# A change to a kernel

A Trainium2 kernel in raw Bass. Each change is traced through the code before it is run; then its result is given, and at the end why.

## The inputs

From the reference program:

~~~python
D_MODEL = 1024
BATCH = 1
SEQ = 256
DEPTH = 1
D_MIX = D_MODEL
D_CONV = D_MIX // 2
CONV_GROUPS = 8
D_GLA = D_MIX - D_CONV
GLA_HEADS = 4
HEAD_V = D_GLA // GLA_HEADS
HEAD_K = HEAD_V // 2
D_GLA_K = GLA_HEADS * HEAD_K
GATE_RANK = 16
GATE_NORMALIZER = 16.0
CHUNK = 64
D_FF = 2816
CONV_WIDTH = 3
EPS = 1e-6
SPLIT_SIZES = (D_CONV, D_CONV, D_CONV,
               D_GLA_K, D_GLA_K, D_GLA, D_GLA,
               GATE_RANK, GATE_RANK)
D_IN = sum(SPLIT_SIZES)
QBLK = 128
P_DIM = 256
MLA_HEADS = 8
Q_LORA = 256
KV_LORA = 128
NOPE_D = 64
ROPE_D = 32
V_D = 64
ROPE_THETA = 10000.0
ML_HEADS = 4
ML_HD = 128
ML_W = ML_HEADS * ML_HD
CONV_K = 4
MIX_W = MLA_HEADS * V_D + ML_W
IN_W = Q_LORA + KV_LORA + ROPE_D + ML_W + ML_W + ML_HEADS + ML_HEADS
N_GROUPS = 4
EXPERTS_PER_GROUP = 8
N_EXPERTS = N_GROUPS * EXPERTS_PER_GROUP
TOP_K = 2
D_EXPERT = 256
MOE_BLK = 128
_drawn_inputs = setup_inputs
def setup_inputs(seed=0):
    out = dict(first_inputs(seed))
    for name, value in second_inputs(seed + 1).items():
        if name != "x":
            out[name + "_2"] = value
    return out
def setup_inputs(seed=0):
    import zlib
    import numpy as np
    out = dict(_drawn_inputs(seed))
    spreads = {}
    factors = {'gate_bias_fwd': 2.871,
     'gate_bias_bwd': 2.804,
     'q_norm_g_2': 8.0,
     'kv_norm_g_2': 7.984,
     'conv_b_2': 3.882,
     'b_igate_2': 64.0,
     'mh_norm_g_2': 13.791,
     'ml_skip_2': 24.863,
     'b_router_group_2': 64.0,
     'b_router_expert_2': 42.057,
     'norm_ple_g_2': 64.0,
     'norm_ffn_g_2': 6.189}
    for name, (base, spread) in spreads.items():
        noise = np.random.default_rng([zlib.crc32(name.encode()), seed]).standard_normal(out[name].shape)
        drawn = base * np.exp(spread * noise) if base else spread * noise
        out[name] = jnp.asarray(drawn.astype(out[name].dtype))
    for name, factor in factors.items():
        out[name] = (out[name] * factor).astype(out[name].dtype)
    return out
~~~

## The kernel

This version passes the check below. Parts that the changes do not touch are left out, as marked.

~~~python
from contextlib import ExitStack
import numpy as np
import concourse.bass as bass
from concourse import mybir
F32 = mybir.dt.float32
F32R = mybir.dt.float32r
BF16 = mybir.dt.bfloat16
I32 = mybir.dt.int32
ALU = mybir.AluOpType
ACT = mybir.ActivationFunctionType
AX = mybir.AxisListType.X
P = 128
SEQ = 256
TB = SEQ // P
D = 1024
KD = D // P
# ... lines 17 to 23 left out
NT = D_FF // P
NPAIR = NT // 2
# ... lines 26 to 34 left out
N_EXP, N_GRP, EPG, F_EXP = 32, 4, 8, 256
COLS = 4
# ... lines 37 to 39 left out
UPC, DNC = 4, 2
CPG = UPC + DNC
NCHUNK = NGRP8 * CPG
UNIT = 4096
# ... lines 44 to 49 left out
        ("conv_b_2", 4), ("mh_norm_g_2", 4), ("ml_skip_2", 4), ("norm_ffn_g_2", 8), ("norm_ple_g_2", 8))
def build(nc, a, out):
    with ExitStack() as ctx:
        sems = {}
# ... lines 54 to 60 stand in the diff
            "pe_route": (("oT_done", 2), ("hmT_done", 2), ("pT_done", 1), ("y2_done", 2), ("logits_done", 2), ("rank_done", 1),
# ... lines 62 to 68 stand in the diff
                         ("skip_ready", 4), ("e_ready", 6), ("pT_ready", 1)),
            "dve_mix1": (("z_ready", 2), ("rest_half", 1), ("cum_ready", 1), ("qk_ready", 6), ("PT_ready", 4),
                         ("m_ready", 2), ("conv_a", 9), ("ya_ready", 1), ("oms_ready", 1), ("on_ready", 2),
# ... lines 72 to 84 left out
        def at(name, n):
            return n + shared[name][1] if name in shared else n
        def sig(name):
            name = shared[name][0] if name in shared else name
            if name not in sems:
                sems[name] = ctx.enter_context(nc.semaphore(name))
            return sems[name]
        def sb(name, shape, dt=F32):
            return ctx.enter_context(nc.sbuf_tensor(name, shape, dt))
        ps = ctx.enter_context(nc.psum_tensor("ps", [P, 8, 512], F32))
        x_tok = sb("x_tok", [P, TB, D])
        hh_at = -(-nc.sbuf_base // 32) * 32
# ... lines 97 to 103 left out
        junk = sb("junk", [P, D])
        gbc_at = -(-nc.sbuf_base // 32) * 32
        gbc = sb("gbc", [P, D])
        ident = sb("ident", [P, P])
        ones = sb("ones", [P, P])
        zb_at = -(-nc.sbuf_base // 32) * 32
        zb = sb("zb", [P, 512], BF16)
# ... lines 111 to 118 left out
        arena_at = -(-nc.sbuf_base // 32) * 32
        NAR = 19072 - (arena_at // 4 + 19072) % 8
# ... lines 121 to 124 left out
        def rounded(name, base, word, n):
            return nc.alloc_sbuf_tensor_at(name, [P, n], F32R, offset=base + 4 * word).ap()
# ... lines 127 to 137 left out
        def v3(t, a_):
            return t.rearrange("p (a b) -> p a b", a=a_)
# ... lines 140 to 157 left out
        Q_IN = off[0]
# ... lines 159 to 168 left out
        gup = take(256)
        rmask = take(512)
        kot = cum.rearrange("p d t -> p (d t)").rearrange("p (b d j c) -> p b d j c", b=2, d=2, j=2)
# ... lines 172 to 178 stand in the diff
        wr = v3(take(288), KD)
        brt = take(36)
        bif = take(8)
# ... lines 182 to 195 left out
        frow3 = hh[0:44, TB * D:TB * D + 3 * P].rearrange("r (t c) -> r t c", t=3)
        FRONT = NAR - 4 * UNIT
# ... lines 198 to 203 left out
        KEEP = off[0]
        assert (arena_at // 4 + KEEP) % 8 == 0
        w_up_parts = rounded("w_up_parts", arena_at, KEEP, 8192).rearrange("p (c part k n) -> p c part k n", c=4, part=2, k=KD)
        w_up_hl = [w_up_parts[:, :, part] for part in range(2)]
        uact_hl = [v4(t, 2, 2) for t in split_pair("uact", arena_at, KEEP + 8192, 1024)]
        hT_hl = [v3(t, KD) for t in split_pair("hT", W_at, 0, 2048)]
        w_dn_hl = [v3(t, 2) for t in split_pair("w_down", W_at, UNIT, 2048)]
        last_dn = [[t[:, 2 * i].rearrange("p k n -> p (k n)") for i in range(2)] for t in w_up_hl]
# ... lines 212 to 323 left out
        RAW = (2, 3, 0, 5)
        HIGH = (1, 4)
        PANEL_DONE = (("k_done", 1), ("v_done", 2), ("gc_done", 2), ("gv_done", 2), ("gb_done", 2), ("go_done", 2), ("y_done", 2))
        dense_low = [rounded(f"dense_low{s}", W_at, s * UNIT, UNIT) for s in RAW]
# ... lines 328 to 354 left out
        def panel_hl(n):
            return [t.rearrange("p (k n) -> p k n", k=KD) for t in (dense_high[n % 2], dense_low[n % 4])]
# ... lines 357 to 580 left out
        def _(act):
# ... lines 582 to 587 left out
            def norm(r, halves=range(TB)):
                for b in halves:
                    if r == 0:
                        act.wait_ge(sig(f"x{b}_landed"), 16)
                    else:
                        act.wait_ge(sig("x_ready"), 2 * (r - 1) + b + 1)
                    link(act.activation(junk[:], x_tok[:, b, :], ACT.Square, scale=D ** -0.5,
# ... lines 595 to 599 left out
            def hand_over(r, b):
                n = 2 * r + b
                for h in range(2):
                    if h == 0:
                        act.wait_ge(sig("y_done"), n + 1)
                    else:
                        act.wait_ge(sig("yg_ready"), 2 * n + 1)
                    act.activation(junk[:, 512 * h:512 * h + 512], ps[:, 4 + 2 * b + h, :], ACT.Square, scale=D ** -0.5,
                                   accum_out=stat[:, 60 + h:61 + h]).then_inc(sig("ysq_ready"), 1)
# ... lines 609 to 616 stand in the diff
                    act.activation(junk[:, 512 * h:512 * h + 512], x_tok[:, b, 512 * h:512 * h + 512], ACT.Square, scale=D ** -0.5,
                                   accum_out=stat[:, 62 + h:63 + h]).then_inc(sig("xhsq_ready"), 1)
                act.wait_ge(sig("xms_ready"), n + 1)
                act.activation(stat[:, c + 2:c + 3], stat[:, c:c + 1], ACT.Sqrt).then_inc(sig("std_ready"), 1)
                act.wait_ge(sig("rstd_ready"), n + 1)
                act.mul(hn[:, b, 512:D], x_tok[:, b, 512:D], stat[:, c + 2:c + 3]).then_inc(sig("hn_half"), 1)
            def round_h(j):
                b, h = divmod(j, 2)
                act.wait_ge(sig("hT_ready"), 4 + j + 1)
                o = (slice(None), slice(4 * h, 4 * h + 4), slice(b * P, b * P + P))
                act.copy(hT_hl[0][o], hT[o]).then_inc(sig("hT_high"), 1)
# ... lines 628 to 630 left out
            for j in range(4):
                b, h = divmod(j, 2)
                act.wait_ge(sig("hT_ready"), j + 1)
                o = (slice(None), slice(4 * h, 4 * h + 4), slice(b * P, b * P + P))
                act.copy(h1[0][o], hT[o]).then_inc(sig("h1_high"), 1)
            def round_panel(n, chunks=range(4)):
# ... lines 637 to 639 left out
                for c in chunks:
                    act.copy(piece(panel_hl(n)[0], n, c), piece(panel(n), n, c)).then_inc(sig("dense_high"), 1)
            round_panel(0)
            act.wait_ge(sig("lr_done"), at("lr_done", 1))
            act.copy(lr[0:48], ps[0:48, 2, 0:SEQ]).then_inc(sig("lr_ready"), 1)
# ... lines 645 to 652 left out
            act.copy(kT, ps[:, 6, :]).then_inc(sig("k_ready"), 1)
            round_panel(2)
            for b in range(TB):
                act.wait_ge(sig("v_done"), at("v_done", b + 1))
                act.copy(v_tok[:, b, :], ps[:, (7, 2)[b], :]).then_inc(sig("v_ready"), 1)
# ... lines 658 to 664 left out
            for h in range(2):
                act.wait_ge(sig("gc_done"), at("gc_done", h + 1))
                act.copy(gcT[:, 2 * h:2 * h + 2, :], ps[:, 3 + h, :]).then_inc(sig("gc_ready"), 1)
            round_panel(4)
            for b in range(TB):
                act.wait_ge(sig("kot_done"), at("kot_done", b + 1))
                act.copy(kot[:, b], ps[:, b, :]).then_inc(sig("kot_ready"), 1)
            round_panel(5)
            for h in range(2):
                act.wait_ge(sig("gb_done"), at("gb_done", h + 1))
                act.copy(gbT[:, 2 * h:2 * h + 2, :], ps[:, 2 + h, :]).then_inc(sig("gb_ready"), 1)
            round_panel(6, (0, 1))
            act.wait_ge(sig("o_done"), at("o_done", 2))
            act.activation(osq, ps[:, 6:8, :], ACT.Square).then_inc(sig("osq_ready"), 1)
            act.wait_ge(sig("ya_ready"), at("ya_ready", 1))
            act.copy(y1[0][:, 0:4, :], yT[:, 0:4, :]).then_inc(sig("y1_high"), 1)
            act.wait_ge(sig("oms_ready"), at("oms_ready", 1))
            act.activation(stat[:, 28:36], stat[:, 20:28], ACT.Sqrt, scale=1.0 / P, bias=epsc[:]).then_inc(sig("ostd_ready"), 1)
            round_panel(6, (2, 3))
            for h in range(2):
                act.wait_ge(sig("go_done"), at("go_done", h + 1))
                act.activation(sgo[:, 2 * h:2 * h + 2, :], ps[:, 4 + h, :], ACT.Silu).then_inc(sig("sgo_ready"), 1)
            act.activation(small[:, 45:46], epsc[:], ACT.Sqrt).then_inc(sig("table_ready"), 1)
            act.dma_start(gbc[:], a["norm_mix_post"][0:1, :].broadcast_to([P, D])).then_inc(sig("gbc_landed"), 16)
            round_panel(7, (0, 1))
            for b in range(TB):
                act.wait_ge(sig("yb_ready"), at("yb_ready", b + 1))
                o = (slice(None), slice(4, 8), slice(b * P, b * P + P))
                act.copy(y1[0][o], yT[o]).then_inc(sig("y1_high"), 1)
            round_panel(7, (2, 3))
            def split_up(p, q, h, chunks=range(4)):
                act.wait_ge(sig(f"up_landed{q}"), h * 32 + 32)
                for c in chunks:
                    i, g = divmod(c, 2)
# ... lines 699 to 710 stand in the diff
                act.wait_ge(sig("up_used"), p * 4 + 4)
                act.wait_ge(sig("cw_ready"), p + 1)
                if not (isinstance(p, int) and p == 0):
                    act.wait_ge(sig("uact_ready"), p)
                for g, c in ((0, cgt[q]), (1, cvt[q])):
                    for i in range(2):
                        w = cwp[q][:, 6 * g + 3 * i + 1:6 * g + 3 * i + 2]
                        act.activation(c[:, i, :], ps[:, 2 * q + i, 256 * g:256 * g + 256], ACT.Copy,
                                       scale=w).then_inc(sig("centre_done"), 1)
                act.wait_ge(sig(f"down_landed{q}"), h * 16 + 16)
                for i in range(2):
                    if not (isinstance(p, int) and p == 0):
                        act.wait_ge(sig("down_used"), p * 2 + i)
                    act.copy(w_dn_hl[0][:, i], DN[q][:, i]).then_inc(sig("down_high"), 1)
                act.wait_ge(sig("tap_done"), p * 8 + 9)
# ... lines 726 to 734 stand in the diff
            conv_mlp(NPAIR - 2, 1, NPAIR // 2 - 1)
            p = NPAIR - 1
# ... lines 737 to 749 stand in the diff
                act.copy(uact_hl[0][:, 0, i], uact[0][:, i]).then_inc(sig("uact_high"), 1)
            act.activation(small[:, 46:47], epsc[:], ACT.Sqrt).then_inc(sig("table_ready"), 1)
            for b in range(TB):
                hand_over(1, b)
            for j in range(4):
                b, h = divmod(j, 2)
                act.wait_ge(sig("hT_ready"), 8 + j + 1)
                o = (slice(None), slice(4 * h, 4 * h + 4), slice(b * P, b * P + P))
                act.copy(h1[0][o], hT[o]).then_inc(sig("hT_high"), 1)
            act.wait_ge(sig("xm_landed"), 16)
            for c in range(4):
                act.copy(proj_high[:, c], PAN[0][:, :, c * P:c * P + P]).then_inc(sig("dense_high"), 1)
            def round_out(parts):
                for h, q in parts:
# ... lines 764 to 766 left out
                    act.copy(wo_part(h, q), PAN[4 + h][:, 2 * q:2 * q + 2, :]).then_inc(sig("dense_high"), 1)
# ... lines 768 to 780 left out
            for h in range(2):
                act.wait_ge(sig("xm_done"), at("xm_done", h + 1))
                for c in (2 * h, 2 * h + 1):
                    act.copy(proj_high[:, c], PAN[1][:, :, c * P:c * P + P]).then_inc(sig("dense_high"), 1)
                act.copy(xmT[:, 2 * h:2 * h + 2, 3:259], v3(ps[:, 6 + h, :], 2)).then_inc(sig("xm_ready"), 1)
# ... lines 786 to 797 left out
            for hp in range(4):
                act.wait_ge(sig("ka_done"), at("ka_done", hp + 1))
                act.copy(kTa[0:64, 2 * hp:2 * hp + 2, :], v3(ps[0:64, 4 + hp, :], 2)).then_inc(sig("kn_ready"), 1)
            for b in range(TB):
                act.wait_ge(sig("v2_done"), at("v2_done", b + 1))
                act.copy(v2[:, b, :, 0:VD], v3(ps[:, b, :], A_HEADS)).then_inc(sig("v2_ready"), 1)
            round_out(WO_PARTS[5:6])
            for h in range(2):
                act.wait_ge(sig("mq_done"), at("mq_done", h + 1))
                act.copy(mqT[:, 2 * h:2 * h + 2, :], v3(ps[:, 2 + h, :], 2)).then_inc(sig("mq_ready"), 1)
# ... lines 808 to 816 left out
            for b in range(TB):
                act.wait_ge(sig("mv_done"), at("mv_done", b + 1))
                act.copy(vext[:, b, :, 0:128], v3(ps[:, 4 + b, :], 4)).then_inc(sig("mv_ready"), 1)
            act.wait_ge(sig("nt_done"), at("nt_done", 1))
            act.wait_ge(sig("sel_built"), 5)
            for r in (0, 64):
                act.copy(nm[r:r + A_HEADS], ps[r:r + A_HEADS, 7, 0:256]).then_inc(sig("nm_high"), 1)
# ... lines 824 to 829 left out
            for b in range(TB):
                act.wait_ge(sig("oT_done"), at("oT_done", b + 1))
                act.copy(h1[0][:, 0:4, b * P:(b + 1) * P], v3(ps[:, b, :], 4)).then_inc(sig("y1_high"), 1)
# ... lines 833 to 835 left out
            for b in range(TB):
                act.wait_ge(sig("ym_ready"), at("ym_ready", b + 1))
                act.copy(h1[0][:, 4:8, b * P:(b + 1) * P], hT[:, 4:8, b * P:(b + 1) * P]).then_inc(sig("y1_high"), 1)
            act.wait_ge(sig("pT_done"), at("pT_done", 1))
            act.copy(pT, v3(ps[:, 0, :], 2)).then_inc(sig("pT_ready"), 1)
# ... lines 841 to 850 left out
            for name in ("sg_ready", "ypa_ready", "ypb_ready", "aT_ready"):
                act.sem_inc(sig(name), 1)
            def act_step(n):
# ... lines 854 to 856 left out
                act.copy(aT, v3(ps[:, 3, 0:256], 2)).then_inc(sig("aT_ready"), 1)
                act.wait_ge(sig("downw_used"), n * DNC + 2 * DNC)
                act.copy(Yp[:, 1, :], ps[:, 2, :]).then_inc(sig("ypb_ready"), 1)
                act.copy(Yp[:, 0, :], ps[:, 3, :]).then_inc(sig("ypa_ready"), 1)
# ... lines 861 to 867 left out
            def last_weight():
                act.wait_ge(sig("moe_done"), 2)
                act.dma_start(gbc[:], a["final_norm_g_2"].rearrange("(a n) -> a n", a=1).broadcast_to([P, D])).then_inc(sig("gbc_landed"), 16)
            def round_gate(pieces):
                for n in pieces:
# ... lines 873 to 875 left out
                    act.copy(wpg_high[h][:, 2 * q:2 * q + 2, :], wpg[h][:, 2 * q:2 * q + 2, :]).then_inc(sig("dense_high"), 1)
            def round_hp(js):
                for j in js:
                    b, h = divmod(j, 2)
                    o = (slice(None), slice(4 * h, 4 * h + 4), slice(b * P, b * P + P))
                    act.wait_ge(sig("hT_ready"), 4 * 4 + j + 1)
                    act.copy(hpT[0][o], hT[o]).then_inc(sig("y1_high"), 1)
# ... lines 883 to 893 left out
            def squares_ple(b):
                act.wait_ge(sig("x_ready"), 2 * 3 + b + 1)
# ... lines 896 to 902 left out
            for b in range(TB):
                act.wait_ge(sig("moe_done"), b + 1)
                act.copy(x_tok[:, b, 512:D], ps[:, 5 + 2 * b, :]).then_inc(sig("xs_ready"), 1)
# ... lines 906 to 926 left out
        def _(dve):
# ... lines 928 to 940 left out
            for j in range(4):
                b, h = divmod(j, 2)
                dve.wait_ge(sig("hT_done"), j + 1)
                dve.tensor_tensor(hT[:, 4 * h:4 * h + 4, b * P:(b + 1) * P], ps[:, j, :].rearrange("p (k t) -> p k t", k=4),
                                  par_c("norm_mix_pre", 4 * h, 4).unsqueeze(2).broadcast_to([P, 4, P]),
                                  ALU.mult).then_inc(sig("hT_ready"), 1)
# ... lines 947 to 951 left out
            def turn_out(r, gain, j):
                b, h = divmod(j, 2)
                bank = (j, j + 2 * b)[r == 2]
                dve.wait_ge(sig("hT_done"), 4 * r + j + 1)
                dve.tensor_tensor(hT[:, 4 * h:4 * h + 4, b * P:(b + 1) * P], v3(ps[:, bank, :], 4),
                                  par_c(gain, 4 * h, 4).unsqueeze(2).broadcast_to([P, 4, P]), ALU.mult).then_inc(sig("hT_ready"), 1)
            def hand_over(r, gain):
                dve.wait_ge(sig("gbc_landed"), 16 * (r + 1))
                for b in range(TB):
                    n = 2 * r + b
                    dve.wait_ge(sig("y_done"), n + 1)
                    for h in (1, 0):
                        if h == 0:
                            dve.wait_ge(sig("ysq_ready"), 2 * n + 1)
                        dve.tensor_tensor(hn[:, b, 512 * h:512 * h + 512], ps[:, 4 + 2 * b + h, :], gbc[:, 512 * h:512 * h + 512],
                                          ALU.mult).then_inc(sig("yg_ready"), 1)
# ... lines 968 to 974 stand in the diff
                    dve.wait_ge(sig("ystd_ready"), n + 1)
                    link(dve.reciprocal(ry, ry))
                    dve.wait_ge(sig("yg_ready"), 2 * n + 2)
# ... lines 978 to 980 left out
                    dve.wait_ge(sig("xh_ready"), 2 * n + 2)
                    dve.sem_inc(sig("x_ready"), 1)
                    c = 4 * (r + 1) + b
# ... lines 984 to 998 stand in the diff
                dve.wait_ge(sig("hT_high"), j + 1)
                dve.tensor_tensor(hT_hl[1][o], hT[o], hT_hl[0][o].bitcast(F32), ALU.subtract).then_inc(sig("hT_low"), 1)
            for j in range(4):
                b, h = divmod(j, 2)
# ... lines 1003 to 1005 left out
            def remainder(n, chunks=range(4)):
                for c in chunks:
                    dve.wait_ge(sig("dense_high"), 4 * n + c + 1)
                    dve.tensor_tensor(piece(panel_hl(n)[1], n, c), piece(panel(n), n, c),
                                      piece(panel_hl(n)[0], n, c).bitcast(F32), ALU.subtract).then_inc(sig("dense_low"), 1)
            remainder(0)
            remainder(1)
            for d, name in enumerate(("gate_bias_fwd", "gate_bias_bwd")):
                dve.wait_ge(sig("pre_done"), at("pre_done", d + 1))
                dve.tensor_tensor(v3(zz[:, d, :], 2), v3(ps[:, 4 + d, :], 2),
                                  par_c(name, 0, 2).unsqueeze(2).broadcast_to([P, 2, SEQ]), ALU.add).then_inc(sig("z_ready"), 1)
# ... lines 1017 to 1031 left out
            dve.sem_inc(sig("rest_ready"), 1)
# ... lines 1033 to 1057 left out
            for k in range(3):
# ... lines 1059 to 1070 left out
                dve.sem_inc(sig("S_ready"), 1)
# ... lines 1072 to 1088 left out
            dve.wait_ge(sig("osq_ready"), at("osq_ready", 1))
            dve.tensor_reduce(stat[:, 20:28], v3(osq.rearrange("p a t -> p (a t)"), 8), AX, ALU.add).then_inc(sig("oms_ready"), 1)
            dve.wait_ge(sig("y1_high"), 1)
            dve.tensor_tensor(y1[1][:, 0:4, :], yT[:, 0:4, :], y1[0][:, 0:4, :].bitcast(F32), ALU.subtract).then_inc(sig("y1_low"), 1)
            dve.wait_ge(sig("ostd_ready"), at("ostd_ready", 1))
            link(dve.reciprocal(stat[:, 28:36], stat[:, 28:36]))
            for b in range(TB):
                dve.tensor_tensor(on[:, b, :].rearrange("p (j h c) -> p h j c", j=2, h=2), o_ps(b),
                                  v4(stat[:, 28:36], 2, 2)[:, :, b, :].unsqueeze(3).broadcast_to([P, 2, 2, P]),
                                  ALU.mult).then_inc(sig("on_ready"), 1)
            remainder(6, (2, 3))
            dve.wait_ge(sig("sgo_ready"), at("sgo_ready", 2))
            for b in range(TB):
                dve.wait_ge(sig("onT_done"), at("onT_done", b + 1))
# ... lines 1103 to 1105 left out
            for b in range(TB):
                o = (slice(None), slice(4, 8), slice(b * P, b * P + P))
                dve.wait_ge(sig("y1_high"), b + 2)
                dve.tensor_tensor(y1[1][o], yT[o], y1[0][o].bitcast(F32), ALU.subtract).then_inc(sig("y1_low"), 1)
            remainder(7, (2, 3))
            def split_up(p, q, chunks=range(4)):
                for c in chunks:
                    i, g = divmod(c, 2)
# ... lines 1114 to 1123 stand in the diff
                if not (isinstance(p, int) and p == 0):
                    dve.wait_ge(sig("tap_done"), p * 8 + 1)
                dve.tensor_copy(cwp[q], cw[:, bass.ds(p * 12, 12)]).then_inc(sig("cw_ready"), 1)
                dve.wait_ge(sig("centre_done"), p * 4 + 4)
                dve.wait_ge(sig("cw_ready"), p + 1)
                for side in range(2):
                    for g, c in ((0, cgt[q]), (1, cvt[q])):
                        for i in range(2):
                            w = cwp[q][:, 6 * g + 3 * i + 2 * side:6 * g + 3 * i + 2 * side + 1]
                            u = ps[:, 2 * q + i, 256 * g:256 * g + 256]
                            if side == 0:
                                o, s = c[:, i, 1:256], u[:, 0:255]
                            else:
                                o, s = c[:, i, 0:255], u[:, 1:256]
                            dve.scalar_tensor_tensor(o, s, w, o, ALU.mult, ALU.add).then_inc(sig("tap_done"), 1)
                    dve.wait_ge(sig("tap_done"), p * 8 + 5 + 4 * side)
                for i in range(2):
                    dve.wait_ge(sig("down_high"), p * 2 + i + 1)
                    dve.tensor_tensor(w_dn_hl[1][:, i], DN[q][:, i], w_dn_hl[0][:, i].bitcast(F32),
                                      ALU.subtract).then_inc(sig("down_low"), 1)
                dve.wait_ge(sig("gact_ready"), p + 1)
                dve.tensor_tensor(uact[q], gact[q], cvt[q], ALU.mult).then_inc(sig("uact_ready"), 1)
                dve.wait_ge(sig("uact_ready"), p + 2)
                dve.wait_ge(sig("uact_high"), p + 1)
                dve.tensor_tensor(uact_hl[1][:, q], uact[q], uact_hl[0][:, q].bitcast(F32), ALU.subtract)\
                   .then_inc(sig("uact_low"), 1)
# ... lines 1150 to 1156 stand in the diff
                conv_mlp(i * 2 + 2, 0, i + 1)
            conv_mlp(NPAIR - 2, 1, NPAIR // 2 - 1)
            p = NPAIR - 1
# ... lines 1160 to 1168 stand in the diff
                        w = cwp[0][:, 6 * g + 3 * i + 2 * side:6 * g + 3 * i + 2 * side + 1]
                        u = ps[:, i, 256 * g:256 * g + 256]
                        if side == 0:
                            o, s = c[:, i, 1:256], u[:, 0:255]
                        else:
# ... lines 1174 to 1179 stand in the diff
                dve.wait_ge(sig("uact_high"), p + 1 + i)
                dve.tensor_tensor(uact_hl[1][:, 0, i], uact[0][:, i], uact_hl[0][:, 0, i].bitcast(F32), ALU.subtract)\
                   .then_inc(sig("uact_low"), 1)
            hand_over(1, "norm_mix_g_2")
            for j in range(4):
                b, h = divmod(j, 2)
                o = (slice(None), slice(4 * h, 4 * h + 4), slice(b * P, b * P + P))
                dve.wait_ge(sig("hT_high"), 4 + j + 1)
                dve.tensor_tensor(h1[1][o], hT[o], h1[0][o].bitcast(F32), ALU.subtract).then_inc(sig("hT_low"), 1)
            def lower_xm(c):
                o = (slice(None), slice(None), slice(c * P, c * P + P))
                dve.wait_ge(sig("dense_high"), 32 + c + 1)
                dve.tensor_tensor(xm_low[o], PAN[0][o], proj_high[:, c].bitcast(F32), ALU.subtract).then_inc(sig("dense_low"), 1)
# ... lines 1193 to 1200 left out
            each = quarter.unsqueeze(1).broadcast_to([P, TB, 2, ROPE // 2])
            link(dve.tensor_copy(ptk, pos.bitcast(I32)))
            link(dve.tensor_tensor(ang, ptk.unsqueeze(2).unsqueeze(3).broadcast_to([P, TB, 2, ROPE // 2]),
                                   invf.unsqueeze(1).unsqueeze(1).broadcast_to([P, TB, 2, ROPE // 2]), ALU.mult))
# ... lines 1205 to 1210 left out
            dve.sem_inc(sig("ang_ready"), 1)
# ... lines 1212 to 1232 left out
            for n, op in ((0, ALU.subtract), (1, ALU.add)):
                dve.tensor_tensor(krt.rearrange("p b (d n c) -> p b d n c", d=2, n=2)[:, :, :, n, :],
                                  kro[0][:, :, n:n + 1, :].broadcast_to([P] + half),
                                  kro[1][:, :, n:n + 1, :].broadcast_to([P] + half), op).then_inc(sig("gk_ready"), 1)
# ... lines 1237 to 1284 left out
            dve.sem_inc(sig("warg_all"), 1)
# ... lines 1286 to 1334 left out
                dve.tensor_tensor(h1[1][o], src, h1[0][o].bitcast(F32), ALU.subtract).then_inc(sig("y1_low"), 1)
# ... lines 1336 to 1502 left out
                    dve.tensor_tensor(hpT[1][o], hT[o], hpT[0][o].bitcast(F32), ALU.subtract).then_inc(sig("y1_low"), 1)
# ... lines 1504 to 1511 left out
                dve.tensor_copy(x_tok[:, b, 0:512], ps[:, 4 + 2 * b, :]).then_inc(sig("x_ready"), 1)
# ... lines 1513 to 1541 left out
        def _(pe):
            def keep_busy(bank, n):
                for _ in range(n):
                    pe.matmul(ps[:, bank, :], zb[:, 0:P], zb[:], start=True, stop=True, skip_group_check=True)
# ... lines 1546 to 1555 left out
            def turn_h(r, b):
                for h in range(2):
                    j = 2 * b + h
                    bank = (j, j + 2 * b)[r == 2]
                    if h == 0:
                        pe.wait_ge(sig("hn_ready"), 2 * r + b + 1)
                    else:
                        pe.wait_ge(sig("hn_half"), 2 * (r - 1) + b + 1)
                    for k in range(4):
                        last = pe.transpose(ps[:, bank, k * P:(k + 1) * P], hn[:, b, (4 * h + k) * P:(4 * h + k + 1) * P], ident[:])
                    last.then_inc(sig("hT_done"), 1)
            def product(o, lhs, rhs, first, last_k):
                pe.matmul(o, lhs[0], rhs[0], start=first, stop=False, skip_group_check=True)
                pe.matmul(o, lhs[0], rhs[1], start=False, stop=False, skip_group_check=True)
                return pe.matmul(o, lhs[1], rhs[0], start=False, stop=last_k, skip_group_check=True)
            def project_T(n, tile, bank, signal):
                for i in range(2):
                    pe.wait_ge(sig("dense_low"), 4 * n + tile + i + 1)
# ... lines 1574 to 1584 left out
            pe.wait_ge(sig("hT_ready"), 4)
# ... lines 1586 to 1600 left out
            for b in range(TB):
                for k in range(KD):
                    pe.wait_ge(sig("dense_low"), 4 + k // 2 + 1)
# ... lines 1604 to 1648 left out
            for b in range(TB):
                for h in range(HEADS):
                    j, hh = divmod(h, 2)
                    o = 256 * b + P * j
                    pe.matmul(ps[:, 6 + hh, o:o + P], PT[:, b, h, :], v_tok[:, b, h * P:(h + 1) * P],
                              start=(j == 0), stop=False, skip_group_check=True)
                for c in (2 * b, 2 * b + 1):
                    r = 64 * (c % 2)
                    for d in range(2):
# ... lines 1658 to 1660 left out
                        for h in range(HEADS):
                            j, hh = divmod(h, 2)
                            o = 256 * b + P * j
                            last = pe.matmul(ps[r:r + 64, 6 + hh, o:o + P],
                                             q_in[64 * hh:64 * hh + 64, d, 256 * j + c * CH:256 * j + (c + 1) * CH],
                                             S_st[64 * hh:64 * hh + 64, 3 * d + k, j, :],
                                             start=False, stop=True, skip_group_check=True)
                last.then_inc(sig("o_done"), 1)
            project(5, "go", (4, 5), (("m_ready", 2), ("m_ready", 2)))
            for b in range(TB):
                pe.wait_ge(sig("on_ready"), at("on_ready", b + 1))
                for h in range(HEADS):
                    last = pe.transpose(ps[:, b, h * P:(h + 1) * P], on[:, b, h * P:(h + 1) * P], ident[:])
# ... lines 1674 to 1713 stand in the diff
                pe.wait_ge(sig("uact_low"), p + 1)
                for i in range(2):
                    pe.wait_ge(sig("down_low"), p * 2 + i + 1)
                    for b in range(TB):
                        for half in range(2):
                            last = product(ps[:, 4 + 2 * b + half, :], [t[:, q, i, b * P:(b + 1) * P] for t in uact_hl],
# ... lines 1720 to 1747 stand in the diff
            pe.wait_ge(sig("c_done"), at("c_done", 2))
            pe.sem_inc(sig("a2_used"), 1)
            def tiles(low, banks, ready, base, signal):
                for h in range(2):
                    for i in range(2):
                        c = 2 * h + i
                        pe.wait_ge(sig(ready), base + c + 1)
                        for k in range(KD):
                            last = product(ps[:, banks[h], 256 * i:256 * i + 256], [proj_high[:, c, k, :], low[:, k, c * P:c * P + P]],
                                           [t[:, k, :] for t in h1], k == 0, k == KD - 1)
                    last.then_inc(sig(signal), 1)
            pe.wait_ge(sig("hT_low"), 8)
            tiles(xm_low, (6, 7), "dense_low", 32, "xm_done")
            pe.wait_ge(sig("cn_ready"), at("cn_ready", 4))
            for b in range(TB):
                for k in range(3):
                    last = pe.transpose(ps[:, b, k * P:(k + 1) * P], cn[:, b, k * P:(k + 1) * P], ident[:])
                last.then_inc(sig("cT_done"), 1)
            pe.wait_ge(sig("gk_ready"), at("gk_ready", 4))
            for b in range(TB):
                for n, t in ((0, krt), (1, trig)):
                    pe.matmul(ps[64:128, 4, 256 * n + b * P:256 * n + (b + 1) * P], t[:, b, :], ident[:], start=True, stop=True)
# ... lines 1770 to 1776 left out
            pe.sem_inc(sig("zw_used"), 1)
# ... lines 1778 to 1814 left out
            pe.sem_inc(sig("uq_used"), 1)
# ... lines 1816 to 1862 left out
            def turned_scores(n):
# ... lines 1864 to 1870 left out
                for hh in range(heads):
                    pe.matmul(o[:, hh, :], v3(selr, A_HEADS)[0:72, h + hh, :], nm[0:72, kb * P:SEQ], start=(hh == 0), stop=False,
                              skip_group_check=True)
                pe.matmul(o[:, :, 0:CH], mrow[0:1, 0:P], mrow[0:1, P:P + CH * heads], start=False, stop=False, skip_group_check=True)
                for hh in range(heads):
                    last = pe.matmul(o[:, hh, :], kTa[:, h + hh, kb * P:(kb + 1) * P], qTa[:, h + hh, kb * P:SEQ], start=False, stop=True,
                                     skip_group_check=True)
                last.then_inc(sig("st_done"), 1)
            def attend(n):
# ... lines 1880 to 1884 left out
                for kb in range(b + 1):
                    for hh in range(4):
                        h = 4 * hq + hh
                        e = EB[:, h, :] if kb else EA[:, h, b * P:(b + 1) * P]
                        last = pe.matmul(o[:, hh, :], e, v2[:, kb, h, :], start=(kb == 0 and hh == 0), stop=(kb == b),
                                         skip_group_check=True)
# ... lines 1891 to 1980 left out
            def set_sum(b, half):
                if half == 0:
                    pe.wait_ge(sig("x_ready"), 4 + b + 1)
                return pe.matmul(ps[:, 4 + 2 * b + half, :], ident[:], x_tok[:, b, 512 * half:512 * half + 512], start=True, stop=False,
                                 skip_group_check=True)
# ... lines 1986 to 2135 left out
def kernel(**inputs):
# ... lines 2137 to 2144 left out
    up = _np.concatenate([_np.asarray(inputs[name])[0] for name in ("w_gate_e_2", "w_up_e_2")], axis=2)
    up = up.reshape(NGRP8, COLS, UPC, 2, P, 2 * F_EXP).transpose(0, 2, 4, 1, 3, 5).reshape(NGRP8, UPC, P, UNIT)
    down = _np.asarray(inputs["w_down_e_2"])[0].reshape(NGRP8, COLS, DNC, P, D).transpose(0, 2, 3, 1, 4).reshape(NGRP8, DNC, P, UNIT)
# ... lines 2148 to 2164 left out
~~~

## The check

Each version is built for the chip and then run in the instruction-level simulator with its race detector on. The run must end, and the outputs must be finite and agree with the reference within bounds. A version can fail by a data race, a semaphore race, a deadlock, NaN or inf, wrong values, a read of memory that it has not written, or a refusal by the build. The simulator fills memory that was never written with NaN and refuses most reads of bytes that still belong to an earlier tile. The race detector takes semaphore waits and drains, with what follows from them, as order. Queue order serves between TensorE's matmuls and transposes, except in the row-tile case below; on another engine it does not order a compute instruction's write after an earlier compute instruction's read, whatever the distance. It also counts as data races, when nothing orders them, two engines on one PSUM bank and 32-partition quadrant, reads included; two matmuls from different row tiles of one tiling mode into one bank and quadrant; and two Pool instructions in which different Q7 cores both read or both write the same 16 partitions, the cores being counted from each operand's start partition. A wait on an engine's compute instruction covers its earlier compute instructions. Most reads of SBUF or PSUM bytes last written under another tensor's name are refused, padding included.

## Change 1, to the kernel above

~~~diff
--- before.py
+++ after.py
@@ -54,7 +54,7 @@
         STEPS = {
             "pe_mix1": (("lr_done", 1), ("q_done", 1), ("pre_done", 2), ("k_done", 1), ("v_done", 2), ("gc_done", 2),
                         ("scores_done", 4), ("kot_done", 2), ("gv_done", 2), ("kv_done", 3), ("gb_done", 2),
-                        ("o_done", 2), ("go_done", 2), ("onT_done", 2)),
+                        ("o_done", 2), ("go_done", 2), ("onT_done", 2), ("u_done", 3), ("u_turned", 1)),
             "pe_mix2": (("c_done", 2), ("xm_done", 2), ("cT_done", 2), ("turned_done", 1), ("z2_done", 2),
                         ("gT_done", 1), ("negM_done", 2), ("qa_done", 4), ("ka_done", 4), ("v2_done", 2),
                         ("mq_done", 2), ("sa_done", 6), ("mk_done", 2), ("mv_done", 2), ("nt_done", 1)),
@@ -62,7 +62,7 @@
                          ("pw_done", 4)),
             "act_mix1": (("lr_ready", 1), ("q_ready", 1), ("ln_ready", 1), ("k_ready", 1), ("v_ready", 2),
                          ("exp_ready", 4), ("gc_ready", 2), ("kot_ready", 2), ("gb_ready", 2),
-                         ("osq_ready", 1), ("ostd_ready", 1), ("sgo_ready", 2)),
+                         ("osq_ready", 1), ("ostd_ready", 1), ("sgo_ready", 2), ("uc_ready", 3)),
             "act_mix2": (("cs_ready", 1), ("cstd_ready", 1), ("gln_ready", 1), ("xm_ready", 2), ("sz_ready", 2),
                          ("xc_ready", 4), ("qn_ready", 4), ("kn_ready", 4), ("v2_ready", 2), ("mq_ready", 2),
                          ("floor_ready", 1), ("wexp_ready", 4), ("mk_ready", 2), ("mv_ready", 2), ("nm_high", 2),
@@ -172,7 +172,7 @@
         PT = la.rearrange("p d t -> p (d t)").rearrange("p (b h i) -> p b h i", b=2, h=4)
         osq = E2
         h1 = [v3(rounded("h1_high", junk_at, 0, 2 * D), KD), v3(rounded("h1_low", hh_at, 0, 2 * D), KD)]
-        y1 = [v3(rounded("y1_high", arena_at, Q_IN, 2 * D), KD), v3(rounded("y1_low", hh_at, 2 * D, 2 * D), KD)]
+        y1 = [v3(rounded("y1_high", arena_at, NAR - UNIT, 2 * D), KD), v3(rounded("y1_low", hh_at, 2 * D, 2 * D), KD)]
         off[0] = 0
         iot = take(SEQ + CAP)
         ustrict = take(P)
@@ -609,8 +609,6 @@
                 act.wait_ge(sig("yms_ready"), n + 1)
                 act.activation(stat[:, 42 + 4 * r + b:43 + 4 * r + b], stat[:, 40 + 4 * r + b:41 + 4 * r + b], ACT.Sqrt)\
                    .then_inc(sig("ystd_ready"), 1)
-                if b == 1 and r == 0:
-                    round_h(0)
                 c = 4 * (r + 1) + b
                 for h in range(2):
                     act.wait_ge(sig("xh_ready"), 2 * n + h + 1)
@@ -699,12 +697,25 @@
                     if not (isinstance(p, int) and p == 0):
                         act.wait_ge(sig("up_used"), p * 4 + c - 3)
                     act.copy(w_up_hl[0][:, c], U[q][:, :, g, i * P:(i + 1) * P]).then_inc(sig("up_high"), 1)
-            split_up(0, 0, 0, (0, 1))
+            split_up(0, 0, 0)
             for b in range(TB):
                 hand_over(0, b)
-            act.dma_start(gbc[:], a["norm_ffn_post"][0:1, :].broadcast_to([P, D])).then_inc(sig("gbc_landed"), 16)
-            for j in range(1, 4):
-                round_h(j)
+                if b == 1:
+                    act.dma_start(gbc[:], a["norm_ffn_post"][0:1, :].broadcast_to([P, D])).then_inc(sig("gbc_landed"), 16)
+                else:
+                    round_h(0)
+                    round_h(1)
+            def copy_up(n, b, c0, c1):
+                act.wait_ge(sig("u_done"), at("u_done", n))
+                act.copy(junk[:, 512 * b + c0 * P:512 * b + c1 * P], ps[:, 5 if b and not c0 else 4, c0 * P:c1 * P]).then_inc(sig("uc_ready"), 1)
+            copy_up(1, 0, 0, 4)
+            round_h(2)
+            round_h(3)
+            copy_up(2, 1, 0, 2)
+            split_up(1, 1, 0, (0, 1))
+            copy_up(3, 1, 2, 4)
+            split_up(1, 1, 0, (2, 3))
+            act.wait_ge(sig("u_turned"), at("u_turned", 1))
             def conv_mlp(p, q, h, more=True):
                 if more:
                     split_up(p + 1, 1 - q, h + q)
@@ -726,9 +737,7 @@
                 act.activation(gact[q], cgt[q], ACT.Silu).then_inc(sig("gact_ready"), 1)
                 act.wait_ge(sig("uact_ready"), p + 2)
                 act.copy(uact_hl[0][:, q], uact[q]).then_inc(sig("uact_high"), 1)
-            act.wait_ge(sig("x_ready"), 2)
-            split_up(0, 0, 0, (2, 3))
-            conv_mlp(0, 0, 0)
+            conv_mlp(0, 0, 0, False)
             with act.Fori(0, NPAIR // 2 - 1) as i:
                 conv_mlp(i * 2 + 1, 1, i)
                 conv_mlp(i * 2 + 2, 0, i + 1)
@@ -737,13 +746,17 @@
             act.wait_ge(sig("cw_ready"), p + 1)
             act.wait_ge(sig("uact_ready"), p)
             act.wait_ge(sig("down_landed0"), (NPAIR // 2) * 16 + 16)
-            for i in range(2):
+            def last_down(i):
                 act.wait_ge(sig("up_used"), p * 4 + 2 * i + 1)
                 act.copy(last_dn[0][i], DN[0][:, i]).then_inc(sig("down_high"), 1)
+            last_down(0)
+            for i in range(2):
                 act.wait_ge(sig("up_used"), p * 4 + 2 * i + 2)
                 for g, c in ((0, cgt[0]), (1, cvt[0])):
                     w = cwp[0][:, 6 * g + 3 * i + 1:6 * g + 3 * i + 2]
                     act.activation(c[:, i, :], ps[:, i, 256 * g:256 * g + 256], ACT.Copy, scale=w).then_inc(sig("centre_done"), 1)
+                if i == 0:
+                    last_down(1)
                 act.wait_ge(sig("tap_done"), p * 8 + 5 + 4 * i)
                 act.activation(gact[0][:, i], cgt[0][:, i], ACT.Silu).then_inc(sig("gact_ready"), 1)
                 act.wait_ge(sig("uact_ready"), p + 2 + i)
@@ -968,7 +981,7 @@
                     dve.wait_ge(sig("ysq_ready"), 2 * n + 2)
                     dve.scalar_tensor_tensor(stat[:, 40 + 4 * r + b:41 + 4 * r + b], stat[:, 60:61], EPS, stat[:, 61:62], ALU.add,
                                              ALU.add).then_inc(sig("yms_ready"), 1)
-                    if b == 1:
+                    if b == 1 and r == 1:
                         turn_out(r + 1, gain, 0)
                         turn_out(r + 1, gain, 1)
                     ry = stat[:, 42 + 4 * r + b:43 + 4 * r + b]
@@ -984,15 +997,19 @@
                     dve.wait_ge(sig("xhsq_ready"), 2 * n + 2)
                     dve.scalar_tensor_tensor(stat[:, c:c + 1], stat[:, 62:63], EPS, stat[:, 63:64], ALU.add,
                                              ALU.add).then_inc(sig("xms_ready"), 1)
-                    if b == 1 and r == 0:
-                        lower_h(0)
                     dve.wait_ge(sig("std_ready"), 2 * (r + 1) + b + 1)
                     dve.reciprocal(stat[:, c + 2:c + 3], stat[:, c + 2:c + 3]).then_inc(sig("rstd_ready"), 1)
                     dve.wait_ge(sig("rstd_ready"), n + 1)
                     dve.tensor_scalar(hn[:, b, 0:512], x_tok[:, b, 0:512], stat[:, c + 2:c + 3], None,
                                       ALU.mult).then_inc(sig("hn_ready"), 1)
-                turn_out(r + 1, gain, 2)
-                turn_out(r + 1, gain, 3)
+                    if r == 0:
+                        for j in (2 * b, 2 * b + 1):
+                            turn_out(r + 1, gain, j)
+                        for j in (2 * b, 2 * b + 1):
+                            lower_h(j)
+                if r == 1:
+                    turn_out(r + 1, gain, 2)
+                    turn_out(r + 1, gain, 3)
             def lower_h(j):
                 b, h = divmod(j, 2)
                 o = (slice(None), slice(4 * h, 4 * h + 4), slice(b * P, b * P + P))
@@ -1114,10 +1131,8 @@
                     dve.wait_ge(sig("up_high"), p * 4 + c + 1)
                     dve.tensor_tensor(w_up_hl[1][:, c], U[q][:, :, g, i * P:(i + 1) * P],
                                       w_up_hl[0][:, c].bitcast(F32), ALU.subtract).then_inc(sig("up_low"), 1)
-            split_up(0, 0, (0, 1))
+            split_up(0, 0)
             hand_over(0, "norm_ffn_pre")
-            for j in range(1, 4):
-                lower_h(j)
             def conv_mlp(p, q, h, more=True):
                 if more:
                     split_up(p + 1, 1 - q)
@@ -1150,7 +1165,6 @@
             dve.wait_ge(sig("params_out"), 3)
             dve.sem_inc(sig("tap_done"), 1)
             dve.sem_inc(sig("uact_ready"), 1)
-            split_up(0, 0, (2, 3))
             conv_mlp(0, 0, 0)
             with dve.Fori(0, NPAIR // 2 - 1) as i:
                 conv_mlp(i * 2 + 1, 1, i)
@@ -1160,9 +1174,11 @@
             dve.wait_ge(sig("tap_done"), p * 8 + 1)
             dve.tensor_copy(cwp[0], cw[:, p * 12:p * 12 + 12]).then_inc(sig("cw_ready"), 1)
             dve.wait_ge(sig("cw_ready"), p + 1)
-            for i in range(2):
+            def last_down(i):
                 dve.wait_ge(sig("down_high"), p * 2 + i + 1)
                 dve.tensor_tensor(last_dn[1][i], DN[0][:, i], last_dn[0][i].bitcast(F32), ALU.subtract).then_inc(sig("down_low"), 1)
+            last_down(0)
+            for i in range(2):
                 dve.wait_ge(sig("centre_done"), p * 4 + 2 * i + 2)
                 for side in range(2):
                     for g, c in ((0, cgt[0]), (1, cvt[0])):
@@ -1174,6 +1190,8 @@
                             o, s = c[:, i, 0:255], u[:, 1:256]
                         dve.scalar_tensor_tensor(o, s, w, o, ALU.mult, ALU.add).then_inc(sig("tap_done"), 1)
                     dve.wait_ge(sig("tap_done"), p * 8 + 1 + 4 * i + 2 * side + 2)
+                if i == 0:
+                    last_down(1)
                 dve.wait_ge(sig("gact_ready"), p + 1 + i)
                 dve.tensor_tensor(uact[0][:, i], gact[0][:, i], cvt[0][:, i], ALU.mult).then_inc(sig("uact_ready"), 1)
                 dve.wait_ge(sig("uact_ready"), p + 2 + i)
@@ -1674,40 +1692,64 @@
                 last.then_inc(sig("onT_done"), 1)
             pe.wait_ge(sig("y1_low"), 1)
             pe.wait_ge(sig("sgo_ready"), at("sgo_ready", 2))
-            for half in range(2):
-                for b in range(TB):
-                    for k in range(4):
-                        pe.wait_ge(sig("dense_low"), 4 * (6 + half) + k // 2 + 1)
-                        product(ps[:, 4 + 2 * b + half, :], [t[:, k, b * P:(b + 1) * P] for t in y1],
-                                [t[:, k, :] for t in panel_hl(6 + half)], k == 0, False)
-            for b in range(TB):
-                pe.wait_ge(sig("y1_low"), b + 2)
-                for half in range(2):
-                    for k in range(4, KD):
-                        pe.wait_ge(sig("dense_low"), 4 * (6 + half) + k // 2 + 1)
-                        last = product(ps[:, 4 + 2 * b + half, :], [t[:, k, b * P:(b + 1) * P] for t in y1],
-                                       [t[:, k, :] for t in panel_hl(6 + half)], False, k == KD - 1)
-                last.then_inc(sig("y_done"), 1)
+            def out_rows(b, half, ks):
+                for k in ks:
+                    pe.wait_ge(sig("dense_low"), 4 * (6 + half) + k // 2 + 1)
+                    last = product(ps[:, 4 + 2 * b + half, :], [t[:, k, b * P:(b + 1) * P] for t in y1],
+                                   [t[:, k, :] for t in panel_hl(6 + half)], k == 0, k == KD - 1)
+                return last
+            out_rows(0, 0, range(4))
+            out_rows(1, 0, range(4))
+            out_rows(0, 1, range(4))
+            pe.wait_ge(sig("y1_low"), 2)
+            out_rows(0, 0, range(4, KD))
+            out_rows(0, 1, range(4, KD)).then_inc(sig("y_done"), 1)
+            out_rows(1, 1, range(4))
+            pe.wait_ge(sig("y1_low"), 3)
+            out_rows(1, 0, range(4, KD))
             turn_h(1, 0)
-            keep_busy(3, 8)
-            for k in range(24):
-                pe.matmul(ps[:, 3, 0:P], y1[0][:, k % KD, 0:P], y1[0][:, k % KD, 0:P], start=True, stop=True, skip_group_check=True)
+            out_rows(1, 1, range(4, KD)).then_inc(sig("y_done"), 1)
+            u_tok = v3(junk[:], TB)
+            def up_tokens(b, c0, c1):
+                pe.wait_ge(sig("up_low"), c1)
+                for k in range(KD):
+                    if k % 4 == 0:
+                        pe.wait_ge(sig("hT_low"), 2 * b + k // 4 + 1)
+                    last = product(ps[:, 5 if b and not c0 else 4, c0 * P:c1 * P], [t[:, k, b * P:(b + 1) * P] for t in hT_hl],
+                                   [t[:, c0:c1, k, :] for t in w_up_hl], k == 0, k == KD - 1)
+                return last
+            def turn_up(b, c0, c1):
+                for c in range(c0, c1):
+                    i, g = divmod(c, 2)
+                    last = pe.transpose(ps[:, i, 256 * g + b * P:256 * g + (b + 1) * P], u_tok[:, b, c * P:(c + 1) * P], ident[:])
+                return last
+            up_tokens(0, 0, 4).then_inc(sig("u_done"), 1)
             turn_h(1, 1)
-            pe.wait_ge(sig("hT_ready"), 4 + 2)
-            keep_busy(0, 8)
             pe.wait_ge(sig("x_ready"), 2)
-            for n in range(4):
-                pe.matmul(ps[:, 4 + n, :], zb[:, 0:P], zb[:], start=True, stop=False, skip_group_check=True)
-            def up(p, q):
-                if not (isinstance(p, int) and p == 0):
-                    pe.wait_ge(sig("tap_done"), p * 8 - 7)
+            for n in range(2):
+                pe.matmul(ps[:, 6 + n, :], zb[:, 0:P], zb[:], start=True, stop=False, skip_group_check=True)
+            pe.wait_ge(sig("uc_ready"), at("uc_ready", 1))
+            turn_up(0, 0, 4)
+            for h in range(2):
+                last = up_tokens(1, 2 * h, 2 * h + 2)
+                last.then_inc(sig("u_done"), 1)
+                pe.sem_inc(sig("up_used"), 2)
+            def last_turns():
+                pe.wait_ge(sig("uc_ready"), at("uc_ready", 2))
+                turn_up(1, 0, 2)
+                pe.wait_ge(sig("uc_ready"), at("uc_ready", 3))
+                turn_up(1, 2, 4).then_inc(sig("u_turned"), 1)
+                for n in range(2):
+                    pe.matmul(ps[:, 4 + n, :], zb[:, 0:P], zb[:], start=True, stop=False, skip_group_check=True)
+            def up(p, q, behind_first=None):
+                pe.wait_ge(sig("tap_done"), p * 8 - 7)
                 for c in range(4):
+                    if c == 1 and behind_first:
+                        behind_first()
                     pe.wait_ge(sig("up_low"), p * 4 + c + 1)
                     i, g = divmod(c, 2)
                     o = ps[:, 2 * q + i, 256 * g:256 * g + 256]
                     for k in range(KD):
-                        if isinstance(p, int) and p == 0 and c == 0 and k % 4 == 0:
-                            pe.wait_ge(sig("hT_low"), 3 + k // 4)
                         last = product(o, [t[:, c, k, :] for t in w_up_hl], [t[:, k, :] for t in hT_hl], k == 0, k == KD - 1)
                     last.then_inc(sig("up_used"), 1)
             def down(p, q):
@@ -1720,28 +1762,52 @@
                                            [t[:, i, 512 * half:512 * half + 512] for t in w_dn_hl], False, True)
                     last.then_inc(sig("down_used"), 1)
             pe.sem_inc(sig("down_used"), 1)
-            up(0, 0)
-            with pe.Fori(0, NPAIR // 2) as i:
+            up(1, 1, last_turns)
+            down(0, 0)
+            up(2, 0)
+            down(1, 1)
+            with pe.Fori(1, NPAIR // 2 - 1) as i:
                 up(i * 2 + 1, 1)
                 down(i * 2, 0)
                 up(i * 2 + 2, 0)
                 down(i * 2 + 1, 1)
-            for b in range(TB):
-                for i in range(2):
-                    pe.wait_ge(sig("uact_low"), NPAIR + i)
-                    pe.wait_ge(sig("down_low"), 2 * (NPAIR - 1) + i + 1)
-                    for half in range(2):
-                        last = product(ps[:, 4 + 2 * b + half, :], [t[:, 0, i, b * P:(b + 1) * P] for t in uact_hl],
-                                       [t[i][:, 512 * half:512 * half + 512] for t in last_dn], False, True)
-                last.then_inc(sig("y_done"), 1)
+            up(NPAIR - 2, 1)
+            down(NPAIR - 3, 0)
+            up(NPAIR - 1, 0)
+            def down_before(b, i, halves):
+                pe.wait_ge(sig("uact_low"), NPAIR - 1)
+                pe.wait_ge(sig("down_low"), 2 * (NPAIR - 2) + i + 1)
+                for half in halves:
+                    product(ps[:, 4 + 2 * b + half, :], [t[:, 1, i, b * P:(b + 1) * P] for t in uact_hl],
+                            [t[:, i, 512 * half:512 * half + 512] for t in w_dn_hl], False, True)
+            def down_last(b, i):
+                pe.wait_ge(sig("uact_low"), NPAIR + i)
+                pe.wait_ge(sig("down_low"), 2 * (NPAIR - 1) + i + 1)
+                for half in range(2):
+                    last = product(ps[:, 4 + 2 * b + half, :], [t[:, 0, i, b * P:(b + 1) * P] for t in uact_hl],
+                                   [t[i][:, 512 * half:512 * half + 512] for t in last_dn], False, True)
+                return last
+            down_before(0, 0, range(2))
+            down_before(0, 1, range(2))
+            down_last(0, 0)
+            down_before(1, 0, range(2))
+            down_before(1, 1, range(1))
+            down_last(0, 1).then_inc(sig("y_done"), 1)
+            down_before(1, 1, range(1, 2))
+            down_last(1, 0)
+            down_last(1, 1).then_inc(sig("y_done"), 1)
             pe.wait_ge(sig("y_done"), 4)
             pe.sem_inc(sig("mlp_done"), 2)
             pe.wait_ge(sig("a2_landed"), 16)
-            keep_busy(0, 16)
-            for b in range(TB):
-                turn_h(2, b)
-                pe.wait_ge(sig("hT_ready"), 4 * 2 + 2 * b + 2)
+            keep_busy(0, 4)
+            turn_h(2, 0)
+            keep_busy(3, 6)
+            for b in range(TB):
                 for k in range(KD):
+                    if k % 4 == 0:
+                        pe.wait_ge(sig("hT_ready"), 4 * 2 + 2 * b + k // 4 + 1)
+                    if b == 0 and k == 6:
+                        turn_h(2, 1)
                     last = pe.matmul(ps[:, 2 + b, 0:424], hT[:, k, b * P:(b + 1) * P], wA[:, k, :],
                                      start=(k == 0), stop=(k == KD - 1))
                 last.then_inc(sig("c_done"), 1)
~~~

### Trace

1. Hunks, in order.
   - STEPS: `u_done` 3 and `u_turned` 1 go at the end of `pe_mix1`, `uc_ready` 3 at the end of `act_mix1`.
   - `y1_high` moves from arena word `Q_IN` to `NAR - UNIT`.
   - ACT `hand_over`: `round_h(0)` leaves.
   - ACT: all of `split_up(0,0,0)` runs before `hand_over`. `copy_up` (banks 4, 5 into `junk`), `split_up(1,...)` in halves and a `u_turned` wait are added.
   - ACT tail: `last_down` is split.
   - DVE: `turn_out`/`lower_h` run per `b` for r=0, the full `split_up(0,0)` comes earlier, and `last_down` is split.
   - PE: `out_rows`, `up_tokens`, `turn_up`, a peeled loop, `down_before`/`down_last`, and new order in the `c_done` products.

2. Shared counters. `u_done` is raised once by `up_tokens(0,0,4)` and twice by the `h` loop, which makes 3. `u_turned` is raised once, afterwards, in `last_turns`. `uc_ready` is raised by three `copy_up` calls after `sgo_ready`. Counts and order agree with STEPS, and each group has a single incrementing engine.

3. `y1_high`, 2048 words, covers arena words NAR-4096 to NAR-2048. NAR is trimmed so that `arena_at // 4 + NAR` is a multiple of 8, and UNIT is one too, so alignment holds. The allocations of the first mixer at that address are left out, so who last used those words cannot be settled here. `w_up_parts` and `uact` cover KEEP to KEEP+10240. KEEP is not printed as a number. Nothing printed contradicts the placement.

4. Output projection. Each bank gets k=0 with `start` once: bank 4, bank 6, bank 5, then bank 7, each before its own k 4..7. `y1_low` 2 gates the b=0 upper half and 3 the b=1 upper half. `y_done` 1 follows banks 4 and 5, `y_done` 2 follows bank 7. `dense_low` 31 and 32 come from DVE `remainder(7, (2, 3))`, which waits for nothing later on PE.

5. Does `turn_h(1, 0)`, placed before the last `out_rows(1, 1, range(4, KD))`, free memory too early? `hT_hl` lies at W_at word 0. Panel 6 low is `RAW[2]`, slot 0, the same words. ACT `round_h(0)` waits on `hT_ready` 5, which needs `hT_done`, and PE issues that after `out_rows(1, 0, ...)`, the last reader of panel 6. Matmuls complete in program order, per the Trainium skill on TensorE. Panel 7 low is slot 5, untouched by `hT_hl`.
   Could `hT` share words with `y1_low` at `hh_at` + 2*D? The definition of `hT` is left out. Even so, `turn_out` j=0,1 write token columns 0:128, while the remaining product reads columns 128:256 of the same [k, 256] layout. The j=2,3 writes wait on `turn_h(1, 1)`, after that product. Closed either way.

6. Handshake of hand_over(0). DVE b=0 raises `hn_ready`, then `turn_out` waits for `hT_done` 5 and 6, which PE gives from `turn_h(1, 0)`. `lower_h` waits for `hT_high` 1 and 2, which ACT gives after `hand_over(0, 0)`. DVE b=1 needs `y_done` 2, and PE does not wait for DVE b=1 before giving it. PE `up_tokens(0, ...)` needs `hT_low` 1, 2 and `up_low` 4; `turn_h(1, 1)` follows and serves DVE b=1. No cycle. `lower_h` is defined before the call, so the Python name resolves.

7. Bank 4 under `up_tokens(0,0,4)`: the ACT square and the DVE `yg` product of b=0 read it. PE has waited for `hT_low` 2, raised after DVE `ysq_ready` and `yg_ready` waits. Ordered. ACT and DVE then work on banks 6 and 7 for b=1. Output 512 fp32 is one bank. The moving operand is [P, 4, 128] against a 2-D output of 512 columns; the existing `mrow` matmul likewise pairs a 2-D operand with a 3-D output, and the element counts match here.

8. `up_tokens(1,0,2)` selects bank 5, columns 0:256; `up_tokens(1,2,4)` selects bank 4, columns 256:512. PE has `uc_ready` 1 by then, so ACT's read of bank 4 is over. `copy_up(2)` reads bank 5 while PE writes bank 4: different banks. `last_turns` waits for `uc_ready` 2 and 3 before zeroing banks 4 and 5. Banks 6 and 7 are zeroed after `x_ready` 2, behind their readers.

9. `junk`. `copy_up` writes 0:512, 512:768 and 768:1024 under the name `junk`, all before the corresponding `turn_up` read. The next ACT writes of `junk` are in `hand_over(1, ...)`, behind the `u_turned` wait. `turn_up` places chunk c at bank i, column 256*g + b*128, where `up` would have put it for q=0. Banks 0 and 1 were last read by `turn_out` j=0,1, before `hT_low` 1.

10. `pe.sem_inc(sig("up_used"), 2)` is a sequencer instruction and may fire before the matmuls end. Can ACT overwrite weights still being read? `split_up(1, 1, 0, (0, 1))` follows `copy_up(2)`, which waits for matmul-attached `u_done` 2. Chunks 2 and 3 follow `copy_up(3)` and `u_done` 3. DVE writes low parts only after `up_high` 5..8. The early increment is covered. ACT's read of banks 0 and 1 in `conv_mlp(0)` needs `up_used` 4, reached early, but `u_turned` was waited for first. DVE taps follow `centre_done`.

11. Start of the pipe. `up(1, 1, last_turns)` waits for `tap_done` 1 (DVE `sem_inc`). Chunk 0 needs `up_low` 5, available because ACT rounded chunks 0, 1 before `copy_up(3)` and DVE enters `split_up(1, 1)`. Then `last_turns` gets `uc_ready` 3, raises `u_turned`, and ACT proceeds. No cycle.

12. Trips: NPAIR = 11. Explicit up 1, down 0, up 2, down 1; Fori i=1..3 gives up 3..8 and down 2..7; then up 9, down 8, up 10. `up(2)` waits for `tap_done` 9 and `up(10)` for 73, both 8(p-1)+1, so the bank's taps are finished.

13. `down_before` no longer raises `down_used`. Total is 1 + 2*9 = 19. ACT at p=9, i=1 waits for 19, met by `down(8)`. The final pair waits on `up_used` instead. Any other waiter on 20 or 21 would be in left-out lines; none is printed.
    Banks: b=0 gets both i of pairs 9 and 10 before `y_done` 3; b=1 gets bank 7's missing half through `range(1, 2)` before `y_done` 4. `uact_low` 10 and `down_low` 19, 20 match pair 9. Nothing rewrites `uact_hl[:, 1]` or `w_dn_hl` meanwhile.

14. `last_down`. ACT does part 0 at `up_used` 41, centres at 42, part 1 at 43, then waits for `tap_done` 85. DVE does part 0, the i=0 taps, then part 1 needing `down_high` 22, already issued by ACT ahead of its tap wait. No circular wait. Overwritten chunks 0 and 2 of `w_up_hl` are finished at 41 and 43.

15. Tail. `turn_h(2, 0)` feeds DVE `turn_out` j=0,1 inside b=1, giving `hT_ready` 9 and 10, awaited at k=0 and 4. `turn_h(2, 1)` at k=6 writes banks 4 and 5, not open bank 2. `keep_busy(3, 6)` hits bank 3, free after `y_done` 4 and later restarted by k=0.

16. Weighing: no fault is met in the printed lines. The riskiest access is the rewriting of `w_up_hl` after the early `up_used` increments, closed by `act.wait_ge(sig("u_done"), at("u_done", n))`. What remains open is the arena neighbourhood of the moved `y1_high`, of the earlier-written chunks 2 and 3, and any unseen `down_used` waiter. The forecast is a pass.

Verdict before the run: it passes the check (chance of passing: 77 in 100).

### Result

The version passed the check.

## Why change 1 passed

A near version failed with a data race:

~~~text
PsumBankConflict: PSUM bank conflict (core 0): Activation READ(ps) and the earlier PE WRITE(ps) both use PSUM bank 5, partitions 0-31, and nothing orders them: the earlier instruction is PE instruction #848 and engine Activation is only synchronized with PE instructions through #829.
Prior Instruction I-4241 :  PE Matmult out=[dt.float32@ps_set+2816:[[4096, 128], [1, 256]]] in=[dt.float32r@w_up_parts_53_set+4864:[[8192, 128], [2048, 2], [1, 128]], dt.float32r@hT_high_56_set+1664:[[2048, 128], [1, 128]]] start_tensor_calc=False stop_tensor_calc=False tile_size=(128, 128) tile_position=(0, 0) 
[cut]
~~~

From that version to this one:

~~~diff
--- before.py
+++ after.py
@@ -708,5 +708,5 @@
             def copy_up(n, b, c0, c1):
                 act.wait_ge(sig("u_done"), at("u_done", n))
-                act.copy(junk[:, 512 * b + c0 * P:512 * b + c1 * P], ps[:, 4 + b, c0 * P:c1 * P]).then_inc(sig("uc_ready"), 1)
+                act.copy(junk[:, 512 * b + c0 * P:512 * b + c1 * P], ps[:, 5 if b and not c0 else 4, c0 * P:c1 * P]).then_inc(sig("uc_ready"), 1)
             copy_up(1, 0, 0, 4)
             round_h(2)
@@ -1716,5 +1716,5 @@
                     if k % 4 == 0:
                         pe.wait_ge(sig("hT_low"), 2 * b + k // 4 + 1)
-                    last = product(ps[:, 4 + b, c0 * P:c1 * P], [t[:, k, b * P:(b + 1) * P] for t in hT_hl],
+                    last = product(ps[:, 5 if b and not c0 else 4, c0 * P:c1 * P], [t[:, k, b * P:(b + 1) * P] for t in hT_hl],
                                    [t[:, c0:c1, k, :] for t in w_up_hl], k == 0, k == KD - 1)
                 return last
@@ -1730,5 +1730,4 @@
                 pe.matmul(ps[:, 6 + n, :], zb[:, 0:P], zb[:], start=True, stop=False, skip_group_check=True)
             pe.wait_ge(sig("uc_ready"), at("uc_ready", 1))
-            pe.matmul(ps[:, 4, :], zb[:, 0:P], zb[:], start=True, stop=False, skip_group_check=True)
             turn_up(0, 0, 4)
             for h in range(2):
@@ -1741,5 +1740,6 @@
                 pe.wait_ge(sig("uc_ready"), at("uc_ready", 3))
                 turn_up(1, 2, 4).then_inc(sig("u_turned"), 1)
-                pe.matmul(ps[:, 5, :], zb[:, 0:P], zb[:], start=True, stop=False, skip_group_check=True)
+                for n in range(2):
+                    pe.matmul(ps[:, 4 + n, :], zb[:, 0:P], zb[:], start=True, stop=False, skip_group_check=True)
             def up(p, q, behind_first=None):
                 pe.wait_ge(sig("tap_done"), p * 8 - 7)
~~~

The likeliest place to break was second-half token rows of the up projection. `copy_up(2, 1, 0, 2)` waits for `u_done` 2 and then reads `ps`, while PE, whose waits in between (`up_low` 4, `hT_low` 3 and 4) are already met and none of which is on ACT's copy, goes straight on to `up_tokens(1, 2, 4)`. The expression `5 if b and not c0 else 4` puts columns 0:256 in bank 5 and columns 256:512 in bank 4, so the two engines are on different banks.

In the near version both used `4 + b`, bank 5 for both halves. The message names an Activation read of bank 5 and PE #848 writing `ps` at 2816 = 5*512 + 256, from `w_up_parts` at 4864 = 2*2048 + 6*128 and `hT_high` at 1664 = 6*256 + 128: chunks 2 and 3, k=6, b=1. Activation was synchronized only through #829, likely the end of the first half: 829 + 6*3 + 1 = 848. Disjoint columns do not help. The deciding rule is in the check's text and the message, and the Trainium skill on PSUM says the same: two engines on one bank and quadrant collide, whatever the address.

Reusing bank 4 is safe: PE waits for `uc_ready` 1 first, and `copy_up(3, 1, 2, 4)` reads it only after `u_done` 3.

The trace in hindsight. Step 8 decided it: "`copy_up(2)` reads bank 5 while PE writes bank 4: different banks" is the split that the near version lacked. Step 16 ranked the `w_up_hl` rewrite as riskiest, with the same `u_done` wait as its closing line.

Step 7 is false in "PE has waited for `hT_low` 2": the first write to bank 4, at k=0, follows only `hT_low` 1, and 2 is awaited at k=4. The ordering survives, because DVE issues `lower_h(0)` after its `ysq_ready` wait and its `yg_ready` products.

Steps 3, 13 and 16 left placements or an unseen `down_used` waiter open in left-out lines; the pass settles these in the simulator only. A chip run was not run.

When a PE product is cut into pieces so that another engine can copy the first piece out early, check that the piece PE writes next lies in another PSUM bank (or quadrant), or that PE first waits for that copy, since separate columns of one bank still collide when nothing orders them.
